# A change to a kernel

A Trainium2 kernel in raw Bass. Each change is traced through the code before it is run; then its result is given, and at the end why.

## The inputs

From the reference program:

~~~python
D_MODEL = 1024
BATCH = 1
SEQ = 256
DEPTH = 1
MEM_LEN = 256
HD = 64
SB_HEADS = 8
FOX_HEADS = 8
MEM_HEADS = 4
MEM_HD = 128
D_SB = SB_HEADS * HD
D_FOX = FOX_HEADS * HD
D_MEM = MEM_HEADS * MEM_HD
N_BRANCH = 3
D_FF = 4 * D_MODEL
BLOCK_Q = 128
EPS = 1e-6
NEG_INF = -1e30
SPLITS = (D_SB, D_SB, D_SB, D_FOX, D_FOX, D_FOX, FOX_HEADS, D_MEM, N_BRANCH * D_MODEL)
D_IN = sum(SPLITS)
DEPTH_2 = 2
N_A_LAYERS = DEPTH_2 // 2
N_B_LAYERS = DEPTH_2 - N_A_LAYERS
Q_BLOCK = 128
NEG_INF_2 = -1e30
NORM_EPS = 1e-6
NSA_HEADS = 16
NSA_GROUPS = 4
NSA_HPG = NSA_HEADS // NSA_GROUPS
NSA_DH = 64
CMP_BLOCK = 32
CMP_STRIDE = 16
CMP_HIDDEN = 256
SLC_BLOCK = 64
SLC_TOP = 16
WINDOW = 512
FORCE_SCORE = 1e4
NSA_IN_WIDTH = NSA_HEADS * NSA_DH + 6 * NSA_GROUPS * NSA_DH + 3 * NSA_HEADS
MLA_HEADS = 8
QK_NOPE = 128
QK_ROPE = 64
MLA_V = 128
Q_LORA = 384
KV_LORA = 256
ROPE_THETA = 10000.0
FFN_HIDDEN = -(-8 * D_MODEL // (3 * 256)) * 256
_drawn_inputs = setup_inputs
def setup_inputs(seed=0):
    out = dict(first_inputs(seed))
    for name, value in second_inputs(seed + 1).items():
        if name != "x":
            out[name + "_2"] = value
    return out
def setup_inputs(seed=0):
    import zlib
    import numpy as np
    out = dict(_drawn_inputs(seed))
    spreads = {}
    factors = {'g_mix_norm': 4.832,
     'g_mem_norm': 8.0,
     'g_fox_q': 8.0,
     'g_fox_k': 8.0,
     'g_mem_q': 8.0,
     'g_mem_k': 8.0,
     'g_mlp_norm': 2.959,
     'a_attn_norm_2': 7.691,
     'a_q_norm_2': 8.0,
     'a_kcmp_norm_2': 8.0,
     'a_kslc_norm_2': 8.0,
     'a_kwin_norm_2': 8.0,
     'a_cmp_pos_k_2': 8.0,
     'a_cmp_pos_v_2': 8.0,
     'a_cmp_k_b1_2': 8.0,
     'a_cmp_v_b1_2': 38.463,
     'kv_norm_2': 8.0,
     'kv_c_norm_2': 8.0,
     'kv_k_norm_2': 8.0,
     'b_attn_norm_2': 8.0,
     'b_q_a_norm_2': 8.0,
     'b_q_norm_2': 8.0,
     'ffn_norm_2': 4.067}
    for name, (base, spread) in spreads.items():
        noise = np.random.default_rng([zlib.crc32(name.encode()), seed]).standard_normal(out[name].shape)
        drawn = base * np.exp(spread * noise) if base else spread * noise
        out[name] = jnp.asarray(drawn.astype(out[name].dtype))
    for name, factor in factors.items():
        out[name] = (out[name] * factor).astype(out[name].dtype)
    return out
~~~

## The kernel

This version passes the check below. Parts that the changes do not touch are left out, as marked.

~~~python
from contextlib import ExitStack
from itertools import zip_longest
import numpy as np
import concourse.bass as bass
from concourse import mybir
F32 = mybir.dt.float32
F32R = mybir.dt.float32r
BF16 = mybir.dt.bfloat16
ALU = mybir.AluOpType
ACT = mybir.ActivationFunctionType
AX = mybir.AxisListType.X
EPS = 1e-6
NEG = -1e30
T = 256
D = 1024
# ... lines 16 to 29 left out
def ins(name, *a, **k):
    return lambda e: OPS[name](e, *a, **k)
GEMMS = [
# ... lines 33 to 73 left out
def build(nc, x_d, mem_d, w_d, c_d, g_d, out_d):
# ... lines 75 to 84 left out
    def emit(eng, fn, waits, inc=True):
        for tok in waits:
# ... lines 87 to 89 left out
            if seen[eng].get(s, 0) < v:
                seen[eng][s] = v
                streams[eng].append(lambda e, s=s, v=v: e.wait_ge(sems[s], v))
        if inc:
            count[eng] += 1
            streams[eng].append(lambda e: fn(e).then_inc(sems[eng], 1))
# ... lines 96 to 98 left out
    def pe(fn, *waits, inc=True):
        return emit("pe", fn, waits, inc)
    def act(fn, *waits):
        return emit("act", fn, waits)
    def dve(fn, *waits):
        return emit("dve", fn, waits)
    def pool(fn, *waits):
        return emit("pool", fn, waits)
    def dma(eng, s, out, in_, *waits):
        count[s] = count.get(s, 0) + 16
        emit(eng, lambda e: e.dma_start(out, in_).then_inc(sems[s], 16), waits, inc=False)
# ... lines 110 to 114 left out
    def copy(out, in_, *waits, scale=1.0):
        return act(ins("activation", out, in_, ACT.Copy, scale=scale), *waits)
# ... lines 117 to 126 left out
    X = sb(ctx, [128, 2, D])
    HT = (sb(ctx, [128, 8, T], F32R), sb(ctx, [128, 8, T], F32R))
    C = sb(ctx, [128, MASK0])
    gB = sb(ctx, [128, 2, D])
    tmpa = sb(ctx, [128, 2, D])
    sqx = sb(ctx, [128, 512])
# ... lines 133 to 143 left out
    def cols(n):
        used[0] += n
        assert used[0] <= 640, used
        return small[:, used[0] - n:used[0]]
    t_id = dma("sp", sem("d_i"), C[:, 0:128], c_d[:, 0:128])
    tx = {}
    for c in range(2):
        for h in range(2):
            cs = slice(c * 512, (c + 1) * 512)
            tx[h, c] = dma("sp", sem(f"d_x{h}{c}"), X[:, h, cs], x_d[0, h * 128:(h + 1) * 128, cs])
# ... lines 154 to 166 left out
    loaded, cutdone = {}, {}
    st = {"load": 0, "cut": 0}
    weight_gain = {"kva": "gkv", "qa": "gmla"}
    def fill():
        while st["load"] < len(chunks) and raw_free[st["load"] % R_RAW] is not None:
            i = st["load"]
            name, b, k, n, w, off = chunks[i]
            src = w_d[off:off + 128 * n * w].rearrange("(p c) -> p c", p=128)
# ... lines 175 to 195 left out
        cutdone[i] = [t1, t2]
# ... lines 197 to 205 left out
    post = []
    def run_post():
        old = post[:]
        post.clear()
        for f in old:
            f()
    bank_free = [[] for _ in range(8)]
    g_turn = [0]
    pending = []
    def put_off(f, n=1, at=None):
        pending.insert(len(pending) if at is None else at, (n, f))
    def flush():
        run_post()
        old = pending[:]
        pending.clear()
        for n, f in old:
            if n == 1:
                f()
            else:
                pending.append((n - 1, f))
# ... lines 226 to 233 left out
    def finish():
        while pending or post:
            step()
    def parts(pair, ks):
        return [(pair[0][:, k, :], pair[1][:, k, :]) for k in ks]
    def need(ready, k, h):
        return [t for hh in ((0, 1) if h is None else (h,)) for t in ready[k, hh]]
    def gemm(name, A, ready, evac, pairs=((0, 1), (2, 3)), only=None):
        KT = [g[1] for g in GEMMS if g[0] == name][0]
        mine = [i for i, c in enumerate(chunks) if c[0] == name and (only is None or c[1] in only)]
        for i in mine:
            _, b, k0, n, w, _ = chunks[i]
# ... lines 246 to 248 left out
            if k0 == 0:
                pair = pairs[g_turn[0] % len(pairs)]
                g_turn[0] += 1
            s = slot_of[i]
            op, rd = A[b] if isinstance(A, dict) else (A, ready)
            for h in range(2):
                for j in range(n):
                    k = k0 + j
# ... lines 257 to 271 stand in the diff
            yield
    done = {}
    def gemm_t(name, A, ready, evac, only=None):
        KT = [g[1] for g in GEMMS if g[0] == name][0]
        for i in [i for i, c in enumerate(chunks) if c[0] == name and (only is None or c[1] in only)]:
            _, b, k0, n, w, _ = chunks[i]
# ... lines 278 to 280 left out
            if k0 == 0:
                pair = ((0, 1), (2, 3))[g_turn[0] % 2]
                g_turn[0] += 1
            s = slot_of[i]
            for p in range(2):
                for j in range(n):
                    k = k0 + j
                    wt = need(ready, k, None) + cutdone[i] + (bank_free[pair[p]] if k == 0 else [])
                    hi, lo = A[k]
                    for f in range(2):
                        c = j * w + (2 * p + f) * 128
                        o = bank[pair[p]][:, f * 256:(f + 1) * 256]
                        wh, wl = whi[:, s, c:c + 128], wlo[:, s, c:c + 128]
                        pe(ins("matmul", o, wh, hi, start=k == 0 and f == 0, stop=False, skip_group_check=True),
                           *wt, inc=False)
                        pe(ins("matmul", o, wh, lo, start=False, stop=False, skip_group_check=True), inc=False)
                        t = pe(ins("matmul", o, wl, hi, start=False, stop=k == KT - 1 and f == 1,
                                   skip_group_check=True), inc=j == n - 1 and f == 1)
# ... lines 299 to 306 stand in the diff
                    bank_free[pair[p]] = free[p]
            yield
    def thin(name, A, ready, tmp, evac):
        i = used_chunks[0]
        assert chunks[i][0] == name
# ... lines 312 to 315 left out
        k0 = tbank()
        o = bank[k0][0:w, 0:T]
        for k in range(n):
            wh, wl = whi[:, s, k * w:(k + 1) * w], wlo[:, s, k * w:(k + 1) * w]
            hi, lo = A[k]
            pe(ins("matmul", o, wh, hi, start=k == 0, stop=False), *need(ready, k, None), *cutdone[i], *bank_free[k0],
               inc=False)
            pe(ins("matmul", o, wh, lo, start=False, stop=False), inc=False)
            t = pe(ins("matmul", o, wl, hi, start=False, stop=k == n - 1), inc=k == n - 1)
        cut_free[s] = [t]
        t = copy(tmp, o, t)
        bank_free[k0] = [t]
        def later():
            for h in range(2):
                k, tp = transposes([tmp[:, h * 128:(h + 1) * 128]], [t])
                bank_free[k] = evac(h, bank[k][:, 0:w], tp)
        put_off(later)
    def alternate(product, name, *a):
# ... lines 334 to 336 left out
        run(product(name, *a, only=range(2, n)))
    def run(g):
        for _ in g:
            pass
# ... lines 341 to 344 left out
    def transposes(srcs, waits):
        k = tbank()
        for j, s in enumerate(srcs):
            n = s.shape[1]
            rows = s.shape[0]
            t = pe(ins("transpose", bank[k][0:n, j * 128:j * 128 + rows], s, ident[0:rows, 0:rows]),
                   t_id, *waits, *bank_free[k], inc=j == len(srcs) - 1)
        return k, t
    def tsplit(src, kt, h, dst, k0, *waits, key=None):
        hi, lo = dst
        toks = {}
        for b in range(0, kt, 4):
            n = min(4, kt - b)
            k, t = transposes([src[:, (b + j) * 128:(b + j + 1) * 128] for j in range(n)], waits)
            p = bank[k][:, 0:n * 128].rearrange("p (k t) -> p k t", t=128)
            oh = hi[:, k0 + b:k0 + b + n, h * 128:(h + 1) * 128]
            ol = lo[:, k0 + b:k0 + b + n, h * 128:(h + 1) * 128]
            t1 = copy(oh, p, t)
            t2 = tt(ol, p, oh.bitcast(F32), ALU.subtract, t1)
            bank_free[k] = [t1, t2]
            for j in range(n):
                toks[(k0 if key is None else key) + b + j, h] = [t1, t2]
        return toks
    def rstd(ss, n, a, b, *waits, on=None):
        t = (on or dve)(ins("tensor_scalar", ss, ss, a, b, ALU.mult, ALU.add), *waits)
        return pool(ins("tensor_tensor", ss, ss, half_[0:ss.shape[0], 0:n], ALU.pow), t, t_half)
    tmp_free = {(h, c): [] for h in range(2) for c in range(2)}
    def tmp_all():
        return [t for f in tmp_free.values() for t in f]
    sqx_free = []
    def square_sum(src, ss, *waits):
# ... lines 376 to 383 stand in the diff
        cs = slice(c * 512, (c + 1) * 512)
        if gi is None:
            put_off(lambda: toks.update(tsplit(src[:, h, cs], 4, h, dst, 4 * c, *waits)))
            return
        t = tt(tmpa[:, h, cs], src[:, h, cs], gB[:, gi % 2, cs], ALU.mult, g_tok[gi], *waits, *tmp_free[h, c])
        def later():
            toks.update(tsplit(tmpa[:, h, cs], 4, h, dst, 4 * c, t))
            tmp_free[h, c] = [pe_now()]
        put_off(later)
# ... lines 393 to 395 left out
    def attention(store, units, free, s_banks=(6, 7), o_banks=(2, 3), lag=1, tick=step):
# ... lines 397 to 402 left out
        for u in units:
            if u["group"] not in groups:
                groups.append(u["group"])
        info = {}
        def stage_a(i):
# ... lines 408 to 414 left out
            if u["mask"] is not None:
                m, c0 = u["mask"]
                w = m.shape[1]
                pe(ins("matmul", v[:, :, c0:c0 + w], identb[:], bm(m, nh), start=True, stop=False, skip_group_check=True),
                   t_idb, t_mask, *rdy, *bank_free[k], inc=False)
                first = False
            for a, hd in enumerate(u["heads"]):
                o = bank[k][:, a * nk:(a + 1) * nk]
                for z, (l, r) in enumerate(hd["products"]):
                    end = z == len(hd["products"]) - 1 and a == nh - 1
                    t = pe(ins("matmul", o, l, r, start=first, stop=end, skip_group_check=True),
                           *rdy, *bank_free[k], inc=end)
# ... lines 427 to 430 left out
            if "scale" in u:
                t1 = tt(mx, mx, u["scale"][0], ALU.mult, t1, u["scale"][1])
# ... lines 433 to 455 left out
        def stage_c(i):
# ... lines 457 to 460 left out
            for hd in u["heads"]:
                vs = hd["values"]
                for c, (rows, v) in enumerate(vs):
                    t = pe(ins("matmul", bank[ob][:, hd['o']:hd['o'] + v.shape[1]], PT[i % nt_][0:rows, z * 128:(z + 1) * 128], v, start=c == 0, stop=c == len(vs) - 1),
                        info[i], *vrdy, *bank_free[ob],
                        inc=hd is u["heads"][-1] and c == len(vs) - 1)
                    z += 1
            pt_free[i % nt_] = [t]
            if u["last"] is not None:
                bank_free[ob] = u["last"](bank[ob], t)
# ... lines 471 to 498 left out
    tc_ = dma("pool", sem("d_c"), C[:, 128:MASK0], c_d[:, 128:MASK0], loaded[1])
    gain_load(1)
    tm = dma("pool", "d_m", memx[:], mem_d.rearrange("o (h p) d -> p (o h) d", p=128))
    t_mask = dma("pool", sem("d_k"), mask_stage, c_d[:, MASK0:LATE0])
    t_h, t_m = {}, {}
    xs, ms = [cols(2), cols(2)], [cols(2), cols(2)]
    for c in range(2):
        for h in range(2):
# ... lines 507 to 517 stand in the diff
        ss = cols(nh)
        t = act(ins("activation", sqx[:, 0:nh * hd], ps, ACT.Square, scale=r[0]), tok, r[1], *sqx_free)
        t = dve(ins("tensor_reduce", ss, sqx[:, 0:nh * hd].rearrange('p (n d) -> p n d', d=hd), AX, ALU.add), t)
        sqx_free[:] = [t]
        t = rstd(ss, nh, a, b, t, on=pool)
        t = pool(ins("tensor_scalar", ss, ss, r[0], None, ALU.mult), t, r[1])
        rel = []
        post.append(lambda: rel.append(tt(out, v, bc(ss, hd), ALU.mult, t, *free)))
        return rel
    def pairs_T(src, n, h, dst, tok, scale=None, d0=0):
        k, t = transposes([src[:, j * 128:(j + 1) * 128] for j in range(n)], [tok])
        p = bank[k][:, 0:n * 128].rearrange("p (k t) -> p k t", t=128)
        t1 = copy(dst[:, d0:d0 + n, h * 128:(h + 1) * 128], p, t, scale=1.0 if scale is None else scale)
        bank_free[k] = [t1]
        return t1, t
    def aug_T(src, n, h, dst, tok, g, d0=0):
        out = []
        for b in range(0, n, 4):
            m = min(4, n - b)
            k, t = transposes([src[:, b + j, :] for j in range(m)], tok)
            p = bank[k][0:66, 0:m * 128].rearrange("p (k t) -> p k t", t=128)
            t1 = copy(dst[:, d0 + b:d0 + b + m, h * 128:(h + 1) * 128], p, t, scale=g)
# ... lines 540 to 549 stand in the diff
        put_off(later)
        return [t1]
    op_x = parts(HT, range(8))
    alternate(gemm, "sbqk", op_x, t_h, ev_sbqk)
    mq_t = []
    for c in range(2):
        for h in range(2):
            t = stage(memx, h, c, G_MEM, mT, t_m, tm)
            mq_t.append(square_sum(memx[:, h, c * 512:(c + 1) * 512], ms[c][:, h:h + 1], tm))
    gain_load(3, t)
    rm, t_rm = row_rstd(ms, mq_t)
    t_mask = dve(ins("tensor_copy", maskb[:], mask_stage), t_mask)
# ... lines 562 to 568 stand in the diff
        t1 = dve(ins("scalar_tensor_tensor", out=f, in0=z, scalar=0.0, in1=l, op0=ALU.min, op1=ALU.subtract), t1)
        tok0["logf", h] = t1
        return [t0]
    thin("flog", op_x, t_h, flt[:], ev_flog)
    Fv = FT[:, :, 40:48]
    def cumsum_F():
        k = tbank()
        fl = [FT[:, h, 32:40] for h in range(2)]
        pe(ins("matmul", bank[k][:, 0:8], cst('upper'), fl[0], start=True, stop=True), tok0["logf", 0], *bank_free[k],
           tc_, inc=False)
        pe(ins("matmul", bank[k][:, 8:16], cst('one'), fl[0], start=True, stop=False), inc=False)
        t = pe(ins("matmul", bank[k][:, 8:16], cst('upper'), fl[1], start=False, stop=True), tok0["logf", 1])
# ... lines 581 to 587 stand in the diff
    run(gemm("sbv", op_x, t_h, ev_sbv))
    def ev_fx(b, h, ps, t):
        if b == 2:
            tok0["fxv", h] = copy(fxv[:, h, :], ps, t, scale=r0[:, h:h + 1])
# ... lines 592 to 598 stand in the diff
        t2 = pool(ins("memset", v[:, :, ocol], 1.0), *stg_free[h])
        def later():
# ... lines 601 to 607 stand in the diff
        p = bank[k][:, 0:n * 128].rearrange("p (k t) -> p k t", t=128)
        t1 = copy(dst[:, d0:d0 + n, h * 128:(h + 1) * 128], p, t, scale=g)
        bank_free[k] = [t1]
# ... lines 611 to 621 stand in the diff
            tok0["mv", h] = copy(mv[:, h, :], ps, t, t_rm, scale=rm[:, h:h + 1])
            return [tok0["mv", h]]
        v = stg[:, h, 0:512].rearrange("p (n d) -> p n d", d=128)
        rel = head_norm(ps, 4, 128, 1.0 / 128, EPS, v, (rm[:, h:h + 1], t_rm), t, *stg_free[h])
# ... lines 626 to 632 stand in the diff
    def stick_breaking():
        e_free = tmp_all()
        for p in range(4):
            rdy = [tok0["sb", b, h] for b in range(2) for h in range(2)]
            tz = []
            for c in range(2):
                hp = slice(64 * c, 64 * c + 64)
                z = bank[6 + c]
                pe(ins("matmul", z[:, 0:256], sbk[hp, p, 0:128], sbq[hp, p, :], start=True, stop=False,
                       skip_group_check=True), *rdy, *bank_free[6 + c], inc=False)
                pe(ins("matmul", z[:, 256:384], sbk[hp, p, 128:256], sbq[hp, p, 128:256], start=False, stop=False,
                       skip_group_check=True), inc=False)
                pe(ins("matmul", z[:, 0:128], identb[:], smaskb, start=False, stop=False, skip_group_check=True),
                   t_idb, t_mask, inc=False)
                tz.append(pe(ins("matmul", z[:, 256:384], identb[:], smaskb, start=False, stop=False,
# ... lines 648 to 651 left out
            ta = act(ins("activation", E2, E1, ACT.Exp, scale=-1.0), *tn, *e_free)
            ta = act(ins("activation", E1, E2, ACT.Ln, bias=1.0), ta)
            ts = [dve(ins("scalar_tensor_tensor", out=E2[:, part[c]], in0=bank[6 + c][:, 0:384], scalar=0.0,
                          in1=E1[:, part[c]], op0=ALU.max, op1=ALU.add), ta) for c in range(2)]
            yield
            tw = []
            for c in range(2):
                pe(ins("matmul", bank[6 + c][:, 0:384], cst('negl'), E2[:, part[c]], start=False, stop=False,
                       skip_group_check=True), ts[c], tc_, inc=False)
                t = pe(ins("matmul", bank[6 + c][:, 128:256], cst('negone'), E2[:, 384 * c + 256:384 * c + 384],
                           start=False, stop=True, skip_group_check=True))
                tw.append(act(ins("activation", E1[:, part[c]], bank[6 + c][:, 0:384], ACT.Exp), t, *ts))
                bank_free[6 + c] = [tw[c]]
            yield
            ob = tbank()
            for c in range(2):
                o = bank[ob][64 * c:64 * c + 64, 0:T]
                vs = [sbv[:, b, (2 * p + c) * 64:(2 * p + c + 1) * 64] for b in range(2)]
                pe(ins("matmul", o, vs[0], E1[:, 384 * c:384 * c + 256], start=True, stop=False),
                   tw[c], tok0["sbv", 0], tok0["sbv", 1], *bank_free[ob], inc=False)
                t = pe(ins("matmul", o[:, 128:256], vs[1], E1[:, 384 * c + 256:384 * c + 384], start=False, stop=True))
            e_free = [t]
            t1 = copy(o_sb[0][:, p, :], bank[ob][:, 0:T], t)
            t2 = tt(o_sb[1][:, p, :], bank[ob][:, 0:T], o_sb[0][:, p, :].bitcast(F32), ALU.subtract, t1)
            bank_free[ob] = [t1, t2]
# ... lines 677 to 681 left out
        for _ in g:
            next(sbg, None)
    run(sbg)
    finish()
    t_mem_used = pe_now()
    M0.close()
# ... lines 688 to 694 stand in the diff
    def tick():
        step()
        next(gate_gen, None)
    o_fx = (sb(L0, [128, 4, T], F32R), sb(L0, [128, 4, T], F32R))
    o_tok = tmpa[:, :, 0:512]
    sb_view = [[x[:, 2 * j:2 * j + 2, :].rearrange("p a t -> p (a t)") for j in range(2)] for x in (sbq, sbk)]
    def finish_into(dst, h, nh, dv, sums, done):
        def f(ob, t):
            r = cols(nh)
# ... lines 704 to 706 left out
            done(h, t2)
            return [t2]
        return f
    sb_used = pe_now()
    o_free = [[sb_used], [sb_used]]
    units = []
# ... lines 713 to 724 stand in the diff
        for u0 in range(0, 8, per):
            hs = []
            for n in range(u0, u0 + per):
                hs.append(dict(products=[(fxq[:, n, h * 128:(h + 1) * 128], fxk[:, n, 0:128 * nkb])],
                               keys=128 * nkb,
                               values=[(128, fxv[:, b, n * 64:(n + 1) * 64]) for b in range(nkb)], o=n * 64))
            units.append(dict(heads=hs, mask=(cmaskb, 128 * h), group=("fox", h), max=cols(per), sum=sums[:, u0:u0 + per],
                              ready=lambda: [t for b in range(2) for g in range(2) for t in tok0["fx", b, g]],
                              vready=lambda: [tok0["fxv", 0], tok0["fxv", 1]],
                              last=finish_into(o_tok[:, h, :], h, 8, 64, sums, done_branch(1))
                              if u0 + per == 8 else None))
    for h in range(2):
        sums = cols(4)
        for u0 in range(0, 4, 2):
            hs = [dict(products=[(mqT[:, n, h * 128:(h + 1) * 128], mkT[:, n, :])], keys=256,
                       values=[(128, mv[:, b, n * 128:(n + 1) * 128]) for b in range(2)], o=n * 128)
                  for n in range(u0, u0 + 2)]
            units.append(dict(heads=hs, mask=None, group=("mem", h), max=cols(2), sum=sums[:, u0:u0 + 2],
                              ready=lambda: [tok0["mq", 0], tok0["mq", 1], tok0["mk", 0], tok0["mk", 1]],
                              vready=lambda: [tok0["mv", 0], tok0["mv", 1]],
# ... lines 745 to 750 stand in the diff
    t_mg = {}
    t_w = {}
    def ev_br(b, h, ps, t):
        nb, i = BRANCHES[b]
        g = gates[:, h, i * D + nb * 512:i * D + nb * 512 + 512]
        o = mg[:, h, nb * 512:(nb + 1) * 512]
        tg = tok0["gate", i * 2 + nb, h]
# ... lines 758 to 760 left out
        t1 = tt(mtmp[:, h, :], ps, g, ALU.mult, t, tg, t_attn_used, *mt_free[h])
        t2 = t_mg[h, nb] = tt(o, o, mtmp[:, h, :], ALU.add, t1, t_mg[h, nb], on=pool if b % 3 == 1 else dve)
        mt_free[h] = [t2]
        if b % 3 == 2:
            put_off(lambda: t_w.update(tsplit(o, 4, h, *((HT, 4) if nb == 0 else (o_sb, 0)), t2, key=4 * nb)))
        return [t1]
    ops = [(parts(o_sb, range(4)), t_oT[0]), (parts(o_fx, range(4)), t_oT[1]), (parts(HT, range(4)), t_oT[2])]
    run(gemm("br", {b: ops[i] for b, (_, i) in enumerate(BRANCHES)}, None, ev_br))
    t_out = []
    def residual(name, A, ready, nxt=(), scale=None):
        p, tq, toks = [cols(2), cols(2)], [], [{} for _ in nxt]
        last = [None]
        def ev_res(b, h, ps, t):
            cs = slice(b * 512, (b + 1) * 512)
            o = X[:, h, cs]
            if scale is None:
                t1 = tt(o, o, ps, ALU.add, t)
            else:
                t1 = dve(ins("scalar_tensor_tensor", out=o, in0=ps, scalar=scale[0][:, h:h + 1], in1=o, op0=ALU.mult,
                             op1=ALU.add), t, scale[1])
            if not nxt:
                t_out.append(dma("sp", sem(f"d_o{h}{b}"), out_d[0, h * 128:(h + 1) * 128, cs], o, t1))
            else:
                last[0] = stage(X, h, b, nxt[0], HT, toks[0], t1)
                tq.append(square_sum(o, p[b][:, h:h + 1], t1))
            return [t1]
        run(gemm(name, A, ready, ev_res))
        if nxt:
            if nxt[0] is not None:
                gain_load(nxt[0] + 2, last[0])
            return toks[0], row_rstd(p, tq)
    nx = residual("wo", parts(HT, range(4, 8)) + parts(o_sb, range(4)), t_w, (G_MLP,))
    L0.close()
    late.append(sb(ctx, [128, NCOL - LATE0]))
    tc_ = dma("pool", sem("d_l"), late[0][:], c_d[:, LATE0:], nx[1][1])
    def ffn(up, down, kt, swiglu, nx, nxt):
        t_h, (r, t_r) = nx
# ... lines 798 to 804 left out
        if swiglu:
            scale = r, t_r
# ... lines 807 to 817 left out
        else:
            r2 = cols(2)
            scale = r2, tt(r2, r, r, ALU.mult, t_r, on=pool)
# ... lines 821 to 846 left out
        nx = residual(down, parts(UT, range(kt)), t_u, nxt, scale)
# ... lines 848 to 850 left out
    N = ExitStack()
    nq = sb(N, [66, 16, T])
    ks, kw = sb(N, [66, 4, T]), sb(N, [66, 4, T])
# ... lines 854 to 867 left out
    t_h, (r, t_r) = nx
    rh = cols(2)
    t_rh = pool(ins("tensor_scalar", rh, r, 0.5, None, ALU.mult), t_r)
    tn = {}
    stg_free = [[], []]
    kd_tok = [[], []]
    def dup_T(i, h, t1, t2):
        k, tp = transposes([dup[:, i, h, g, :, :].rearrange("p a d -> p (a d)") for g in range(4)], [t1, t2])
        p = bank[k][:, :].rearrange("p (g t) -> p g t", t=128)
        t3 = copy(KD[i][0:64, :, h * 128:(h + 1) * 128], p[0:64], tp)
        if h == 0:
            t4 = dve(ins("tensor_copy", KD[i][64:128, :, 0:127], p[64:128, :, 1:128]), tp)
        else:
            t4 = dve(ins("tensor_copy", KD[i][64:128, :, 127:255], p[64:128, :, :]), tp)
        bank_free[k] = [t3, t4]
        kd_tok[i] += [t3, t4]
    def ev_q(b, h, ps, t):
        v = stg[:, h, :].rearrange("p (n d) -> p n d", d=66)
        rel = head_norm(ps, 8, 64, 1.0, 64 * EPS, v[:, :, 0:64], (r[:, h:h + 1], t_r), t, *stg_free[h])
        a = h * 32 + b * 16
        t1 = pool(ins("tensor_copy", v[:, :, 64:66], cst("qaug")[:, a:a + 16].rearrange('p (n c) -> p n c', c=2)),
                  tc_, *stg_free[h])
# ... lines 890 to 896 stand in the diff
            rel = []
            for i in range(2):
# ... lines 899 to 905 stand in the diff
            dst, dv, g = ((ks, vs_, "gns"), (kw, vw, "gnw"))[b - 1]
            v = stg[:, h, 0:264].rearrange("p (n d) -> p n d", d=66)
            tn["v", b, h] = copy(dv[:, h, :], ps[:, 256:512], t, t_r, scale=r[:, h:h + 1])
            rel = head_norm(ps[:, 0:256], 4, 64, 1.0 / 64, EPS, v[:, :, 0:64], (r[:, h:h + 1], t_r), t, tn["v", b, h],
                           *stg_free[h])
            t1 = pool(ins("tensor_copy", v[:, :, 64:66], bm(cst("kaug")[:, h * 2:h * 2 + 2], 4)), tc_, *stg_free[h])
# ... lines 912 to 918 stand in the diff
        t1 = act(ins("activation", o, ps, ACT.Tanh, scale=rh[:, h:h + 1]), t, t_rh)
        t2 = dve(ins("tensor_scalar", o, o, 0.5, 0.5, ALU.mult, ALU.add), t1)
        tn["g", h] = t2
        if h == 0:
            tn["g", h] = tt(ng[:, 0, :].rearrange("p (n c) -> p n c", c=3)[:, :, 0],
                            ng[:, 0, :].rearrange("p (n c) -> p n c", c=3)[:, :, 0],
                            cst("rowv")[:, 0:1].to_broadcast([128, 16]), ALU.mult, t2, tc_)
# ... lines 926 to 929 left out
    for i, pos in enumerate(("posk", "posv")):
        for g in range(4):
            v = KD[i][:, g, :].rearrange("p (j k c) -> p j k c", k=8, c=2)
            for a in range(2):
                src = v[:, a:a + 15, :, 0].rearrange("p j k -> p k j")
                dst = blk[:, a * 8:(a + 1) * 8, g * 15:(g + 1) * 15]
                pos_ = cst(pos)[:, a * 8:(a + 1) * 8]
                t = tt(dst, src, bc(pos_, 15), ALU.add, *kd_tok[i], tc_, *(t_blk[0] if i else []))
        t1 = copy(blks[i][0][:], blk[:], t)
        t_blk.append([t1, tt(blks[i][1][:], blk[:], blks[i][0][:].bitcast(F32), ALU.subtract, t1)])
    thin("ngate", op_h, t_h, ngt[:], ev_ngate)
    run(gemm("nsq0", op_h, t_h, lambda b, h, ps, t: ev_q(0, h, ps, t)))
    def mlp(i, name, b1):
        o = bank[6 + i][0:60, 0:256]
        hi, lo = blks[i]
        for c in [c for c in range(len(chunks)) if chunks[c][0] == name]:
# ... lines 946 to 948 left out
            s, k0 = slot_of[c], chunks[c][2]
            for j in range(8):
                k = k0 + j
                wh, wl = whi[:, s, j * 256:(j + 1) * 256], wlo[:, s, j * 256:(j + 1) * 256]
                pe(ins("matmul", o, hi[:, k, :], wh, start=k == 0, stop=False), *t_blk[i], *cutdone[c], *bank_free[6 + i],
                   inc=False)
                pe(ins("matmul", o, hi[:, k, :], wl, start=False, stop=False), inc=False)
                t = pe(ins("matmul", o, lo[:, k, :], wh, start=False, stop=k == 15), inc=j == 7)
            cut_free[s] = [t]
        x, y = gx[:, i, :], gy[:, i, :]
        t = tt(x, o, cst(b1, 60), ALU.add, t, tc_)
        bank_free[6 + i] = [t]
        t = tt(y, x, x, ALU.mult, t)
        t = dve(ins("tensor_scalar", y, y, 0.044715, 1.0, ALU.mult, ALU.add), t)
        t = tt(y, y, x, ALU.mult, t)
        t = act(ins("activation", y, y, ACT.Tanh, scale=0.7978845608028654), t)
        def rest():
            t1 = dve(ins("tensor_scalar", y, y, 0.5, 0.5, ALU.mult, ALU.add), t)
            t1 = tt(y, x, y, ALU.mult, t1)
            def later():
                k, tp = transposes([y[:, 0:128], y[:, 128:256]], [t1])
                tn["hid", i] = copy(hid[i][:, :, :], bank[k][:, 0:256].rearrange("p (a t) -> p a t", a=2)[:, :, 0:60], tp)
                bank_free[k] = [tn["hid", i]]
            put_off(later)
        post.append(rest)
# ... lines 974 to 979 stand in the diff
        o = bank[ob][0:60, 0:64]
        for ht in range(2):
            t = pe(ins("matmul", o, hid[i][:, ht, :], w2[:, ht * 64:(ht + 1) * 64], start=ht == 0, stop=ht == 1),
                   tn["hid", i], tc_, *bank_free[ob], inc=ht == 1)
        if i == 1:
            tn["vc"] = copy(vc[:], o, t)
            bank_free[ob] = [tn["vc"]]
            return
        ss = cols(1)[0:60]
        t1 = act(ins("activation", sqx[0:60, 0:64], o, ACT.Square, accum_out=ss), t, *sqx_free)
        sqx_free[:] = [t1]
        t1 = rstd(ss, 1, 1.0 / 64, EPS, t1)
        t1 = dve(ins("tensor_scalar", kst[:, 0:64], o, ss, None, ALU.mult), t1)
        bank_free[ob] = [t1]
        t2 = pool(ins("tensor_copy", kst[:, 64:66], cst('caug', 60)), tc_)
        def later():
            k, t3 = transposes([kst[:]], [t1, t2])
            tn["kc"] = copy(kcT[:], bank[k][0:66, 0:60], t3, scale=cst("gnc", 66))
            bank_free[k] = [tn["kc"]]
        put_off(later, at=1)
    run(gemm("nsq1", op_h, t_h, lambda b, h, ps, t: ev_q(1, h, ps, t)))
    put_off(lambda: compressed(0), at=0)
    put_off(lambda: compressed(1), at=1)
# ... lines 1003 to 1011 left out
    def fin_nsa(br, h, hg, sums):
        def f(ob, t):
            f8 = cols(8)
# ... lines 1015 to 1024 left out
            t3 = t_ot[h, hg] = tt(dst, dst, tmp, ALU.add, t2, t_ot[h, hg], on=pool if br == ORDER[1] else dve)
# ... lines 1026 to 1038 left out
    for hg in range(2):
        for h in range(2):
            for br in ORDER:
                sums = cols(8)
                nkb = 1 if br == 0 else h + 1
                per = 4 // nkb
                for u0 in range(0, 8, per):
                    hs = []
                    for n in range(hg * 8 + u0, hg * 8 + u0 + per):
# ... lines 1048 to 1050 left out
                        if br == 0:
                            hs.append(dict(products=[(q, kcT[:])], keys=60, values=[(60, vc[:])], o=o))
                        else:
                            kk, vv = ((ks, vs_), (kw, vw))[br - 1]
                            hs.append(dict(products=[(q, kk[:, g, 0:128 * nkb])], keys=128 * nkb,
                                           values=[(128, vv[:, b, g * 64:(g + 1) * 64]) for b in range(nkb)], o=o))
                    mask = (cmpmb[:, (h * 4 + g) * 60:(h * 4 + g + 1) * 60], 0) if br == 0 else (cmaskb, 128 * h)
                    units.append(dict(heads=hs, mask=mask, group=("nsa", h, br, hg), max=cols(per),
# ... lines 1059 to 1065 left out
    A = ExitStack()
    kpe = sb(A, [128, 2, 64])
# ... lines 1068 to 1077 left out
    t_h, (r, t_r) = nx
    ro = tmpa[:, 1, :].rearrange("p (h d) -> p h d", h=2)
    rt = tmpa[:, 0, :].rearrange("p (j d) -> p j d", j=4)
    s_free = [[], []]
    for i, g in enumerate(("grq", "grk")):
        for h in range(2):
            co, si = cst("cos")[:, h * 32:(h + 1) * 32], cst("sin")[:, h * 32:(h + 1) * 32]
            g1, g2 = cst(g)[:, 0:32], cst(g)[:, 32:64]
            for j, (a, b) in enumerate(((co, g1), (si, g2), (si, g1), (co, g2))):
                t_tab = tt(tabs[:, i, h, j, :], a, b, ALU.mult, tc_, t_r, on=pool)
    ro_free, rt_free = [[], []], []
    def rope(src, n, i, h, out, waits, on):
        x1, x2 = src[:, :, 0:32], src[:, :, 32:64]
        p = [rt[:, j, 0:n * 32].rearrange("p (n d) -> p n d", d=32) for j in range(4)]
        t = [tt(p[j], (x1, x2, x1, x2)[j], bm(tabs[:, i, h, j, :], n), ALU.mult, t_tab, *waits, *rt_free, *tmp_all(), on=on)
             for j in range(4)]
        ta = tt(out[:, :, 0:32], p[0], p[1], ALU.subtract, t[0], t[1], on=on)
        tb = tt(out[:, :, 32:64], p[2], p[3], ALU.add, t[2], t[3], on=on)
        rt_free[:] = [ta, tb]
# ... lines 1097 to 1102 stand in the diff
            w = n * 128
            t1 = act(ins("activation", sqx[:, 0:w], ps[:, 0:w], ACT.Square, scale=r[:, h:h + 1], accum_out=ss), t, t_r,
# ... lines 1105 to 1110 stand in the diff
            t3 = rstd(ss, 1, 1.0 / w, EPS, t1, on=pool)
            scl[key, h] = ss, tt(ss, ss, r[:, h:h + 1], ALU.mult, t3, on=pool)
# ... lines 1113 to 1126 stand in the diff
        t = dve(ins("tensor_reduce", ss, sqx[:, 0:w].rearrange('p (n d) -> p n d', n=n), AX, ALU.add), t)
        sqx_free[:] = [t]
        return t
    def rope_T(src, h, dst, toks, waits):
        for c in range(2):
            k, tp = transposes([src[:, 4 * c + j, :] for j in range(4)], waits)
            t6 = copy(dst[:, 4 * c:4 * c + 4, h * 128:(h + 1) * 128],
                      bank[k][0:64, :].rearrange("p (k t) -> p k t", t=128), tp)
            bank_free[k] = [t6]
            toks.setdefault((h, c), []).append(t6)
# ... lines 1137 to 1143 stand in the diff
        t5 = tt(r3, rk[:, h, :].unsqueeze(1).to_broadcast([128, 8, 64]), bc(kn_, 64), ALU.mult, *ta["rk", h], t, *ro_free[h],
                *tmp_all(), on=pool)
        def mult():
            t4 = tt(stg[:, h, :].rearrange("p (n d) -> p n d", d=128), knr[:, h, :].rearrange("p (n d) -> p n d", d=128),
                    bc(kn_, 128), ALU.mult, t, *s_free[h])
            def later():
                for c in range(2):
                    t6, tp = g_T(stg[:, h, c * 512:(c + 1) * 512], 4, h, kn, t4, cst("gkk"), d0=4 * c)
# ... lines 1152 to 1158 stand in the diff
        s, t_s = scl["c", h]
        t1 = ta["kv", b, h] = copy(dst[:, h, (b % 2) * 512:(b % 2 + 1) * 512], ps, t, t_s, scale=s)
        if b < 2:
# ... lines 1162 to 1175 stand in the diff
        s, t_s = scl["a", h]
        o = qraw[:, h, b * 512:(b + 1) * 512]
        t1 = copy(o, ps, t, t_s, scale=s)
        if b == 0:
            ta["qs", 0, h] = head_squares(o, 8, qsum[:, h * 8:h * 8 + 8], t1)
            def later(o=o):
# ... lines 1182 to 1184 left out
                put_off(lambda: rope_T(r3, h, qr, tq, t5))
            put_off(later)
            return [t1]
        ta["qs", b, h] = head_squares(o, 4, qsum[:, 12 + h * 8 + b * 4:16 + h * 8 + b * 4], t1)
        def later():
            t6, _ = g_T(o, 4, h, qn, t1, cst("gqq"), d0=4 * b - 4)
            tq.setdefault((h, b - 1), []).append(t6)
        put_off(later)
        if b == 2:
            sq = qsum[:, 16 + h * 8:24 + h * 8]
            t2 = tt(sq, sq, qsum[:, h * 8:h * 8 + 8], ALU.add, *[ta["qs", a, h] for a in range(3)], on=pool)
            scl["q", h] = sq, rstd(sq, 8, 1.0, 192 * EPS, t2, on=pool)
        return [t1]
    run(gemm("qb", parts(low, range(2, 5)), ta["a"], ev_qb))
# ... lines 1199 to 1201 left out
    def fin_mla(h, c, sums):
        def f(ob, t):
            f4 = cols(4)
# ... lines 1205 to 1208 left out
            put_off(lambda: t_w.update(tsplit(o, 4, h, *((low, 0) if c == 0 else (HT, 4)), t2, key=4 * c)), 2)
            return [t2]
        return f
    def rdy_mla(h, c):
        return lambda: [*tq[h, c], *[t for a in range(h + 1) for t in tk[a, c]]]
    def vr_mla(h, c):
        return lambda: [ta["kv", 2 + c, a] for a in range(h + 1)]
    for c in range(2):
        for h in range(2):
            nkb, per = h + 1, 4 // (h + 1)
            sums = cols(4)
            for u0 in range(0, 4, per):
                hs = []
                for n in range(c * 4 + u0, c * 4 + u0 + per):
                    hs.append(dict(products=[(qn[:, n, h * 128:(h + 1) * 128], kn[:, n, 0:128 * nkb]),
# ... lines 1224 to 1228 left out
                units.append(dict(heads=hs, mask=(cmaskb, 128 * h), group=("mla", h, c), max=cols(per),
                                  scale=(scl["q", h][0][:, n0:n0 + per], scl["q", h][1]),
# ... lines 1231 to 1240 left out
    for s, v in t_out:
        streams["sp"].append(lambda e, s=s, v=v: e.wait_ge(sems[s], v))
# ... lines 1243 to 1324 left out
    for name, key in (("gfq", "g_fox_q"), ("gfk", "g_fox_k"), ("gnq", "a_q_norm_2"), ("gnc", "a_kcmp_norm_2"),
                      ("gns", "a_kslc_norm_2"), ("gnw", "a_kwin_norm_2")):
# ... lines 1327 to 1372 left out
~~~

## The check

Each version is built for the chip and then run in the instruction-level simulator with its race detector on. The run must end, and the outputs must be finite and agree with the reference within bounds. A version can fail by a data race, a semaphore race, a deadlock, NaN or inf, wrong values, a read of memory that it has not written, or a refusal by the build. The simulator fills memory that was never written with NaN and refuses most reads of bytes that still belong to an earlier tile.

## Change 1, to the kernel above

~~~diff
--- before.py
+++ after.py
@@ -257,15 +257,14 @@
                     o = bank[pair[h]][:, 0:w]
                     wh, wl = whi[:, s, j * w:(j + 1) * w], wlo[:, s, j * w:(j + 1) * w]
                     sh, sl = (x[:, h * 128:(h + 1) * 128] for x in op[k])
-                    wt = need(rd, k, h) + cutdone[i] + (bank_free[pair[h]] if k == 0 else [])
+                    wt = need(rd, k, h) + [cutdone[i][0]] + (bank_free[pair[h]] if k == 0 else [])
                     pe(ins("matmul", o, sh, wh, start=k == 0, stop=False), *wt, inc=False)
-                    pe(ins("matmul", o, sh, wl, start=False, stop=False), inc=False)
+                    pe(ins("matmul", o, sh, wl, start=False, stop=False), cutdone[i][1], inc=False)
                     t = pe(ins("matmul", o, sl, wh, start=False, stop=k == KT - 1), inc=j == n - 1)
                 if k0 + n == KT:
                     done[h] = t
             cut_free[s] = [t]
-            if k0 + n == min(KT, 4 if KT <= 8 else 8) or n == 8:
-                flush()
+            flush()
             if k0 + n == KT:
                 for h in range(2):
                     bank_free[pair[h]] = evac(b, h, bank[pair[h]][:, 0:w], done[h])
@@ -299,8 +298,7 @@
                 if k0 + n == KT:
                     done[p] = t
             cut_free[s] = [t]
-            if k0 + n == min(KT, 4):
-                flush()
+            flush()
             if k0 + n == KT:
                 free = evac(b, [bank[pair[p]] for p in range(2)], [done[0], done[1]])
                 for p in range(2):
@@ -376,8 +374,8 @@
         t = act(ins("activation", sqx[:, 0:src.shape[1]], src, ACT.Square, accum_out=ss), *waits, *sqx_free)
         sqx_free[:] = [t]
         return t
-    def row_rstd(p, toks):
-        r = cols(2)
+    def row_rstd(p, toks, r=None):
+        r = cols(2) if r is None else r
         t = tt(r, p[0], p[1], ALU.add, *toks, on=pool)
         return r, rstd(r, 2, 1.0 / D, EPS, t, on=pool)
     def stage(src, h, c, gi, dst, toks, *waits):
@@ -507,11 +505,15 @@
             t = stage(X, h, c, G_MIX, HT, t_h, tx[h, c])
             if c == 0:
                 step()
-    tq = [square_sum(X[:, h, c * 512:(c + 1) * 512], xs[c][:, h:h + 1], tx[h, c]) for c in range(2) for h in range(2)]
-    r0, t_r0 = row_rstd(xs, tq)
     gain_load(2, t)
+    r0 = cols(2)
     rh = cols(2)
-    t_rh = pool(ins("tensor_scalar", rh, r0, 0.5, None, ALU.mult), t_r0)
+    tok0 = {}
+    def factors():
+        tq = [square_sum(X[:, h, c * 512:(c + 1) * 512], xs[c][:, h:h + 1], tx[h, c]) for c in range(2) for h in range(2)]
+        tok0["r"] = row_rstd(xs, tq, r0)[1]
+        tok0["rh"] = pool(ins("tensor_scalar", rh, r0, 0.5, None, ALU.mult), tok0["r"])
+    post.append(factors)
     stg_free = [[], []]
     def head_norm(ps, nh, hd, a, b, out, r, tok, *free):
         v = ps.rearrange("p (n d) -> p n d", d=hd)
@@ -540,10 +542,9 @@
             bank_free[k] = [t1]
             out.append(t1)
         return out, t
-    tok0 = {}
     def ev_sbqk(b, h, ps, t):
         src = (fxv, stg)[b]
-        t1 = copy(src[:, h, 0:512], ps, t, t_r0, scale=r0[:, h:h + 1])
+        t1 = copy(src[:, h, 0:512], ps, t, tok0["r"], scale=r0[:, h:h + 1])
         def later():
             tok0["sb", b, h], tp = pairs_T(src[:, h, :], 4, h, (sbq, sbk)[b], t1, 0.125 if b == 0 else None)
             stg_free[h] = [tp]
@@ -562,7 +563,7 @@
     def ev_flog(h, ps, t):
         z, na, e_, l, f = (FT[:, h, 8 * i:8 * i + 8] for i in range(5))
         t0 = dve(ins("scalar_tensor_tensor", out=z, in0=ps, scalar=r0[:, h:h + 1], in1=cst("bf"), op0=ALU.mult,
-                     op1=ALU.add), t, tc_, t_r0)
+                     op1=ALU.add), t, tc_, tok0["r"])
         t1 = act(ins("activation", na, z, ACT.Abs), t0)
         t1 = act(ins("activation", e_, na, ACT.Exp, scale=-1.0), t1)
         t1 = act(ins("activation", l, e_, ACT.Ln, bias=1.0), t1)
@@ -581,7 +582,7 @@
         tF = dve(ins("tensor_copy", Fv, bank[k][:, 0:16].rearrange('p (h n) -> p h n', n=8)), t)
         bank_free[k] = [tF]
         tok0["F"] = dve(ins("tensor_scalar", FT[:, :, 48:56], Fv, -1.0, None, ALU.mult), tF)
-    put_off(cumsum_F, 2)
+    put_off(cumsum_F, 3)
     def ev_sbv(b, h, ps, t):
         tok0["sbv", h] = copy(sbv[:, h, :], ps, t, scale=r0[:, h:h + 1])
         return [tok0["sbv", h]]
@@ -592,7 +593,7 @@
             return [tok0["fxv", h]]
         v = stg[:, h, :].rearrange("p (n d) -> p n d", d=66)
         a, bb = (1.0, 64 * EPS) if b == 0 else (1.0 / 64, EPS)
-        rel = head_norm(ps, 8, 64, a, bb, v[:, :, 0:64], (r0[:, h:h + 1], t_r0), t, *stg_free[h])
+        rel = head_norm(ps, 8, 64, a, bb, v[:, :, 0:64], (r0[:, h:h + 1], tok0["r"]), t, *stg_free[h])
         fcol, ocol = (64, 65) if b == 0 else (65, 64)
         src = FT[:, h, 40:48] if b == 0 else FT[:, h, 48:56]
         t1 = pool(ins("tensor_copy", v[:, :, fcol], src), tok0["F"], *stg_free[h])
@@ -601,7 +602,7 @@
             tok0["fx", b, h], tp = aug_T(v, 8, h, (fxq, fxk)[b], [*rel, t1, t2, t_mask],
                                          cst("gfq" if b == 0 else "gfk", 66))
             stg_free[h] = [tp]
-        put_off(later)
+        put_off(later, 2)
         return rel
     def g_T(src, n, h, dst, tok, g, d0=0):
         k, t = transposes([src[:, j * 128:(j + 1) * 128] for j in range(n)], [tok])
@@ -611,11 +612,11 @@
         return t1, t
     def ev_mq(b, h, ps, t):
         v = stg[:, h, 0:512].rearrange("p (n d) -> p n d", d=128)
-        rel = head_norm(ps, 4, 128, 1.0, 128 * EPS, v, (r0[:, h:h + 1], t_r0), t, *stg_free[h])
+        rel = head_norm(ps, 4, 128, 1.0, 128 * EPS, v, (r0[:, h:h + 1], tok0["r"]), t, *stg_free[h])
         def later():
             tok0["mq", h], tp = g_T(stg[:, h, :], 4, h, mqT, rel[0], cst("gmq"))
             stg_free[h] = [tp]
-        put_off(later)
+        put_off(later, 2)
         return rel
     def ev_mkv(b, h, ps, t):
         if b == 1:
@@ -626,7 +627,7 @@
         def later():
             tok0["mk", h], tp = g_T(stg[:, h, :], 4, h, mkT, rel[0], cst("gmk"))
             stg_free[h] = [tp]
-        put_off(later)
+        put_off(later, 2)
         return rel
     t_oT = [{}, {}, {}]
     E1, E2 = tmpa[:, 0, 0:768], tmpa[:, 1, 0:768]
@@ -688,7 +689,7 @@
     gates = sb(L0, [128, 2, 3 * D])
     def ev_gate(b, h, ps, t):
         o = gates[:, h, b * 512:(b + 1) * 512]
-        t1 = act(ins("activation", o, ps, ACT.Tanh, scale=rh[:, h:h + 1]), t, t_rh, t_mem_used)
+        t1 = act(ins("activation", o, ps, ACT.Tanh, scale=rh[:, h:h + 1]), t, tok0["rh"], t_mem_used)
         tok0["gate", b, h] = pool(ins("tensor_scalar", o, o, 0.5, 0.5, ALU.mult, ALU.add), t1)
         return [t1]
     gate_gen = gemm("gate", op_x, t_h, ev_gate, pairs=((0, 1),))
@@ -713,12 +714,14 @@
     def done_branch(i):
         def f(h, t):
             def later():
-                if i == 2:
-                    run(gate_gen)
                 t_oT[i].update(tsplit(o_tok[:, h, :], 4, h, o_fx if i == 1 else HT, 0, t))
                 o_free[h] = tmp_free[h, 0] = tmp_free[h, 1] = [pe_now()]
-            put_off(later, 2)
+            if i == 1:
+                put_off(later, 2)
+            else:
+                after_gates.append(later)
         return f
+    after_gates = []
     for h in range(2):
         nkb, per = h + 1, 4 // (h + 1)
         sums = cols(8)
@@ -745,6 +748,8 @@
                               last=finish_into(o_tok[:, h, :], h, 4, 128, sums, done_branch(2)) if u0 == 2 else None))
     attention(sb_view, units, [sb_used], tick=tick)
     run(gate_gen)
+    for f in after_gates:
+        put_off(f)
     mg, mtmp = fx_view
     t_attn_used = pe_now()
     mt_free = [[], []]
@@ -890,7 +895,7 @@
         def later():
             tn["q", b, h], tp = aug_T(v, 8, h, nq, [*rel, t1], cst("gnq", 66), d0=b * 8)
             stg_free[h] = [tp]
-        put_off(later)
+        put_off(later, 2)
         return rel
     def ev_nsa(b, h, ps, t):
         if b == 0:
@@ -899,7 +904,7 @@
                 src = ps[:, i * 256:(i + 1) * 256].rearrange("p (g d) -> p g d", d=64)
                 t1 = copy(dup[:, i, h, :, 0, :], src, t, t_r, scale=r[:, h:h + 1])
                 t2 = pool(ins("tensor_copy", dup[:, i, h, :, 1, :], dup[:, i, h, :, 0, :]), t1)
-                put_off(lambda i=i, t1=t1, t2=t2: dup_T(i, h, t1, t2))
+                put_off(lambda i=i, t1=t1, t2=t2: dup_T(i, h, t1, t2), 2)
                 rel = [t1]
             return rel
         else:
@@ -912,7 +917,7 @@
             def later():
                 tn["k", b, h], tp = aug_T(v, 4, h, dst, [*rel, t1], cst(g, 66))
                 stg_free[h] = [tp]
-            put_off(later)
+            put_off(later, 2)
             return rel
     def ev_ngate(h, ps, t):
         o = ng[:, h, :]
@@ -974,6 +979,7 @@
     mlp(0, "cmpk", "b1k")
     flush()
     mlp(1, "cmpv", "b1v")
+    flush()
     def compressed(i):
         w2 = cst("w2k" if i == 0 else "w2v")
         ob = tbank()
@@ -1097,6 +1103,7 @@
         return [ta, tb]
     ta = {}
     scl = {}
+    ksum, qsum = cols(32), cols(32)
     def low_rank(k0, n, gcol, key):
         def f(b, h, ps, t):
             ss = cols(1)
@@ -1105,6 +1112,9 @@
                      *sqx_free)
             sqx_free[:] = [t1]
             if key == "c":
+                ta["kc", h] = act(ins("activation", sqx[:, 256:320], ps[:, 256:320], ACT.Square, scale=r[:, h:h + 1],
+                                      accum_out=ksum[:, h * 8:h * 8 + 1]), t, t_r, *sqx_free)
+                sqx_free[:] = [ta["kc", h]]
                 t1 = ta["kpe", h] = copy(kpe[:, h, :], ps[:, 256:320], t, t_r, scale=r[:, h:h + 1])
             c = tmpa[:, h, 512:512 + w] if key == "c" else tmpa[:, h, 0:w]
             t2 = tt(c, ps[:, 0:w], cst(gcol), ALU.mult, t1, tc_, *tmp_all())
@@ -1113,14 +1123,13 @@
             def later():
                 ta.setdefault(key, {}).update(tsplit(c, n, h, low, k0, t2, key=0))
                 tmp_free[h, key == "c"] = [pe_now()]
-            put_off(later)
+            put_off(later, 1 if key == "c" else 2)
             return [t1, t2]
         return f
     op_h = parts(HT, range(8))
     run(gemm("kva", op_h, t_h, low_rank(0, 2, "gkc", "c")))
     run(gemm("qa", op_h, t_h, low_rank(2, 3, "gqa", "a")))
     tk, tq = {}, {}
-    ksum, qsum = cols(32), cols(32)
     def head_squares(src, n, ss, *waits):
         w = src.shape[1]
         t = act(ins("activation", sqx[:, 0:w], src, ACT.Square), *waits, *sqx_free)
@@ -1137,7 +1146,7 @@
         return tp
     def k_heads(h):
         kc, kn_ = ksum[:, h * 8:h * 8 + 1], ksum[:, 16 + h * 8:24 + h * 8]
-        t = dve(ins("tensor_scalar", kn_, kn_, kc, 192 * EPS, ALU.add, ALU.add), ta["kc", h], ta["ks", 0, h], ta["ks", 1, h])
+        t = pool(ins("tensor_scalar", kn_, kn_, kc, 192 * EPS, ALU.add, ALU.add), ta["kc", h], ta["ks", 0, h], ta["ks", 1, h])
         t = pool(ins("tensor_tensor", kn_, kn_, half_[:, 0:8], ALU.pow), t, t_half)
         t = pool(ins("tensor_scalar", kn_, kn_, 192.0 ** 0.5, None, ALU.mult), t)
         r3 = ro[:, h, :].rearrange("p (n d) -> p n d", d=64)
@@ -1152,7 +1161,7 @@
                     tk.setdefault((h, c), []).append(t6)
                 ro_free[h] = [rope_T(r3, h, kr, tk, [t5])]
                 s_free[h] = ro_free[h]
-            put_off(later, 2)
+            put_off(later, 3)
         post.append(mult)
     def ev_kvb(b, h, ps, t):
         dst = knr if b < 2 else vv
@@ -1162,14 +1171,10 @@
             ta["ks", b, h] = head_squares(knr[:, h, b * 512:(b + 1) * 512], 4, ksum[:, 16 + h * 8 + b * 4:20 + h * 8 + b * 4],
                                           t1)
         if b == 0:
-            kc = ksum[:, h * 8:h * 8 + 1]
-            ta["kc", h] = act(ins("activation", sqx[:, 0:64], kpe[:, h, :], ACT.Square, accum_out=kc), ta["kpe", h],
-                              *sqx_free)
-            sqx_free[:] = [ta["kc", h]]
             ta["rk", h] = rope(kpe[:, h, :].rearrange("p (n d) -> p n d", d=64), 1, 1, h, rk[:, h, :].unsqueeze(1),
                                [ta["kpe", h]], pool)
         if b == 1:
-            post.append(lambda: k_heads(h))
+            k_heads(h)
         return [t1]
     run(gemm("kvb", parts(low, range(2)), ta["c"], ev_kvb))
     def ev_qb(b, h, ps, t):
~~~

### Trace

1. Hunks in order.
- gemm: the hi·hi matmul waits on `cutdone[i][0]`, the `wl` matmul on `cutdone[i][1]`; `flush()` after every chunk.
- gemm_t: `flush()` every chunk.
- row_rstd: optional `r`.
- Prologue: `factors` moved into `post`; tokens `tok0["r"]`, `tok0["rh"]`.
- head_norm callers, ev_sbqk, ev_flog: new token names.
- cumsum_F delay 2→3; fx, mq, mkv, nsq, dup_T, nsa-key `later` delay 1→2 (`stg`, `dup`).
- ev_gate: `tok0["rh"]`. done_branch: branches other than 1 go to `after_gates` (`o_tok` in `tmpa`, `HT`).
- Extra `flush()` after `mlp(1)`.
- low_rank: rope-key square from PSUM into `sqx[:,256:320]`, `ksum`; delay 1 for "c", 2 for "a" (`tmpa`).
- k_heads: on pool, called directly; its `later` delay 2→3. `ksum, qsum` allocated earlier.

2. Split cut waits. `cutdone[i] = [t1, t2]`. Could `wh` be read before its cut? That depends on which token covers which half; the lines that make them are left out. The third matmul reads `wh` after both waits in PE order, and the second reads `wl` after the second token. Nothing printed contradicts the pairing.

3. `factors`. Is `tok0["r"]` present at the first `ev_sbqk`? `post.append(factors)` precedes the product. Each gemm chunk ends with `flush()`, which calls `run_post()` before evac, so the key exists. The pool writes `r0`; ACT waits on the token in `ev_sbqk`, so later ACT reads of `r0` in `ev_sbv` follow it. `rh` is rebound only after the gates. Closed.

4. Flush counts. `mlp` indexes `j * 256` for j up to 7, so a slot holds at least 2048 columns, and w=512 fits n=4. KT=8 then has two chunks per block, so two flushes. The old condition fired once, at k0+n=4. Delay 2 now means: evac b, flush (2→1), flush (runs), evac b+1. For `ev_fx`, `stg_free[h]` is set before the next write of `stg`, and `rel` is filled by the first `run_post` after the evac. Closed for mq, mkv, nsq and nsa-key on the same count.

5. cumsum_F at 3: sbv flushes give 2, then 1; the first chunk of fx runs it. `tok0["F"]` exists before `ev_fx` b=0, whose evac comes after the second flush. `tok0["logf", h]` comes from thin's `later`, delay 1, run in sbv's first flush. Closed.

6. after_gates. The mem `later` writes `HT`, which the gate products read. It is queued after `run(gate_gen)`. Its copies wait on a transpose token, and the PE page says matmuls complete in program order, so gate matmuls are done. The `br` product with KT=4 flushes in its block 0, before a later block can ask for `t_oT[2]`; `BRANCHES` itself is left out, so its first entry is not checked. `tmp_free` is also set there, before `wo` stages into `tmpa`.

7. mlp and compressed. After `mlp(1)`, `flush()` runs `rest`, whose `put_off(later)` joins the same flush, so `tn["hid", 1]` exists before `compressed(1)`. Closed.

8. ksum square. `t` and `t_r` are waited; the destination is `sqx[:,256:320]`, beside the 256-column square in `sqx[:,0:256]`. ACT may read PSUM and write SBUF. `ta["kc", h]` is set in kva, well before k_heads. `ksum` was moved up to be allocated first, with no growth in `cols`. Closed.

9. k_heads. Old: the next chunk's `prepare` k_heads, flush 1 `mult` (2→1), flush 2 `later`. New: direct, the next chunk's `prepare` `mult`, flush 1 (3→2), flush 2 (→1), flush 3 `later`. `later` comes one flush later, still before the q rope takes `ro_free`. The pool `tensor_scalar` operands are in SBUF. Its inputs `ta["ks", 0/1, h]` are set earlier in the b=1 evac. Closed.

10. low_rank "a" delay 2. Evac of qa for h=0 writes, on DVE, `c = tmpa[:, h, 0:w]`, that is `tmpa[:,0,0:384]`, token t2. Its `later` transposes `c` on PE and only then sets `tmp_free[h, 0] = [pe_now()]`. The next product is `run(gemm("kvb", ...))` on `parts(low, range(2))`, so KT=2. With w=512 each block fits one slot (1024 columns), giving one flush per block, unlike the two assumed in step 4.

11. Trip by hand.
- qa last chunk: flush, then evac; pending has the two "a" laters at 2.
- kvb b=0: matmuls, flush: 2→1, not run.
- evac b=0, h=0: `ta["rk", h] = rope(...)` on pool.
- kvb b=1: matmuls, flush: 1→run; only now are the transposes of `c` emitted.
In the old version, delay 1 ran them in kvb b=0's flush, before rope.

12. Do the rope bytes overlap? `rt = tmpa[:, 0, :]` viewed as 4 × 256, and n=1, so products go to columns 0–31, 256–287, 512–543 and 768–799 of `tmpa[:,0]`. The first two lie inside `tmpa[:,0,0:384]`, the qa row of h=0. The second falls in the third 128-column piece to be transposed.

13. Does any wait order them? Rope waits `t_tab, *waits, *rt_free, *tmp_all()`. `waits` is `ta["kpe", 0]`, from kva. `rt_free` is empty. `tmp_all()` is evaluated at emission, when `tmp_free[0, 0]` is still the value from before qa; `tmp_free[0, 1]` covers only the "c" transposes, run in qa's first flush. The pool queue had waited on ACT's square t1 through `rstd(..., on=pool)`, but DVE's write of `c` starts after that same t1, so neither t2 nor the transposes are covered. The PE transposes wait on t2 and bank tokens, none of which is rope's token in the printed lines. Pool write against DVE write, and pool write against PE read, are both unordered. The overview page in the Trainium skill says engines are independent and synchronise only through semaphores.

14. What follows from the order taken? If the pool lands after DVE and before PE, `low` k-tiles 2 and 4 take rope products and query values go wrong. On any order the accesses stay unordered, which a race detector reports. The h=1 row `tmpa[:,1,0:384]` is untouched by `rt`; k_heads writes `ro` in the evac of b=1, after the flush that set `tmp_free`, so that is covered.

15. Weighing. Steps 3 to 9 close, except the hidden cut lines and `BRANCHES`. The fault of steps 10 to 13 does not depend on schedule, because it lies in the emitted waits. The clobbered values are its consequence and rank second. The forecast is a data race on `tmpa[:,0,0:32]` and `tmpa[:,0,256:288]` between rope on pool and the qa low-rank row.

Verdict before the run: it fails with a data race (chance of passing: 5 in 100).

### Result

The version failed with a data race.

~~~text
RaceCondition: Single-core race (core 0)
WRITE(t9) without proper synchronization with prior op READ(t9) which is PE instruction #4885, but this WRITE is only synchronized with PE instructions through #4860.
Prior Instruction I-5399 :  PE Matmult out=[dt.float32@ps4_set:[[512, 128], [1, 128]]] in=[dt.float32@t7_set:[[652, 128], [1, 128]], dt.float32@t9_set:[[2048, 128], [1, 128]]] start_tensor_calc=True stop_tensor_calc=True is_transpose=True tile_size=(128, 128) tile_position=(0, 0) 
Current Instruction I-10588 :  PL TensorTensor wait:S[s_pe]>=484 out=[dt.float32@t9_set:[[2048, 128], [1, 32]]] in=[dt.float32@t78_set:[[128, 128], [1, 32]], dt.float32@t35_set+494:[[1790, 128], [1, 32]]] op=AluOpType.mult  update:S[s_pool]++1
~~~

## Trying a fix

Steps 10 to 13 found this. The write is rope's first product in `tmpa[:, 0, 0:32]`, waiting for `s_pe` 484 and synchronized with PE only through #4860; the read is the first qa transpose, PE #4885. The qa `later` must set `tmp_free[h, 0]` before rope collects `tmp_all()`; delay 1 does.

~~~diff
--- before.py
+++ after.py
@@ -1124,5 +1124,5 @@
                 ta.setdefault(key, {}).update(tsplit(c, n, h, low, k0, t2, key=0))
                 tmp_free[h, key == "c"] = [pe_now()]
-            put_off(later, 1 if key == "c" else 2)
+            put_off(later)
             return [t1, t2]
         return f
~~~

At delay 1 both qa `later` calls run in the flush of kvb block 0, before its evac calls rope, so `tmp_all()` holds a PE token past the transposes, which themselves wait on the DVE write. The k_heads counts and the `cols` total stay as they are. What remains is a fault that the stop hid in kvb, qb or the MLA units; none shows in the printed lines, so a pass is likely. Chance of passing: 86 in 100.

The patched version passed the check.

The pass confirms that the race is gone; the patched version was not run on a chip. The patch cures it: Pool now waits for the qa transposes. It gives up the extra flush for "a". The message prints the wait `S[s_pe]>=484` and the bound #4860; it does not say that increment 484 is #4860. The wait list in the code also holds `t_tab` and `ta["kpe", h]`, of which the printed instruction shows no wait. That `pe_now()` gives a token for the PE work emitted so far rests on left-out lines; the pass agrees with it. No run tested the other hunks alone.

## Why change 1 failed

The deciding rule, from the code, is that a wait list is frozen at emission: `*tmp_all()` knows only readers already emitted. Before the change, delay 1 ran the qa transposes in the flush of kvb block 0, which set `tmp_free` before rope read it. A chip would be exposed too: the skill's overview makes engines independent except for semaphores, so an early Pool write could corrupt the qa row (not run).

The trace in hindsight. The forecast was right, decided by steps 10 to 13: late transposes, overlapping columns, stale `tmp_all()`. A false detail, in step 9: "Its inputs `ta["ks", 0/1, h]` are set earlier in the b=1 evac"; `ta["ks", 0, h]` is set in the b=0 evac and `ta["ks", 1, h]` in b=1. The conclusion there stands. Steps 4 and 10 took the chunk widths from left-out lines; the distance of 25 between the two PE instructions fits one slot per kvb block. Steps 2 and 6 leaned on left-out cut lines and `BRANCHES`; the patched version keeps both changes and the check did not object. Step 13's second pair, Pool against DVE on the same bytes, is not in the message; the patched version orders it as well, since the transposes that rope waits for themselves wait on the DVE write.

To carry over. When a deferred reader of a shared scratch buffer is delayed by one more flush, check every writer emitted in between: a wait list read from a free-token table at emission knows nothing of a reader not yet emitted, so compare the byte ranges.
